# A change to a kernel

A Trainium2 kernel in Tile. Each change is traced through the code before it is run; then its result is given, and at the end why.

## The inputs

From the reference program:

~~~python
D_MODEL = 1024
BATCH = 1
SEQ = 512
DEPTH = 1
MEM_LEN = 256
EPS = 1e-6
BRANCH_WIDTH = 512
N_BRANCH = 3
A_WIDTH = BRANCH_WIDTH
A_HEADS = 8
A_HEAD_DIM = A_WIDTH // A_HEADS
A_CONV = 4
RG_C = 8.0
B_HEADS = 4
B_DK = BRANCH_WIDTH // B_HEADS
B_DV = BRANCH_WIDTH // B_HEADS
B_CONV = 4
B_CHUNK = 64
C_WIDTH = BRANCH_WIDTH
C_GROUP = 16
C_GROUPS = C_WIDTH // C_GROUP
C_STATE = 64
X_HEADS = 4
X_HEAD_DIM = D_MODEL // X_HEADS
D_FF = 3 * D_MODEL
FFN_CONV = 3
IN_SPLITS = (A_WIDTH, A_WIDTH,
             B_HEADS * B_DK, B_HEADS * B_DK,
             B_HEADS * B_DV, B_HEADS * B_DV,
             B_HEADS, B_HEADS,
             C_WIDTH,
             N_BRANCH * D_MODEL)
D_IN = sum(IN_SPLITS)
kernel_name = "hybrid_rglru_deltanet_s5_block"
~~~

The reference program's inputs, by name, type and shape:

~~~text
x: float32 [1, 512, 1024]
mem: float32 [1, 256, 1024]
mix_norm: float32 [1, 1024]
w_in: float32 [1, 1024, 6664]
b_gate: float32 [1, 3072]
a_conv_w: float32 [1, 4, 512]
a_conv_b: float32 [1, 512]
a_w_r: float32 [1, 8, 64, 64]
a_b_r: float32 [1, 512]
a_w_i: float32 [1, 8, 64, 64]
a_b_i: float32 [1, 512]
a_lam: float32 [1, 512]
b_conv_w: float32 [1, 4, 1536]
b_a_log: float32 [1, 4]
b_dt_bias: float32 [1, 4]
b_norm: float32 [1, 128]
c_lam_re: float32 [1, 32, 64]
c_lam_im: float32 [1, 32, 64]
c_log_dt: float32 [1, 32]
c_b_re: float32 [1, 32, 64, 16]
c_b_im: float32 [1, 32, 64, 16]
c_c_re: float32 [1, 32, 16, 64]
c_c_im: float32 [1, 32, 16, 64]
c_d: float32 [1, 512]
c_glu_w: float32 [1, 512, 512]
c_glu_b: float32 [1, 512]
w_branch: float32 [1, 3, 512, 1024]
w_out: float32 [1, 1024, 1024]
xa_norm: float32 [1, 1024]
mem_norm: float32 [1, 1024]
xa_w_q: float32 [1, 1024, 1024]
xa_w_kv: float32 [1, 1024, 2048]
xa_w_o: float32 [1, 1024, 1024]
ffn_norm: float32 [1, 1024]
ffn_w_up: float32 [1, 1024, 6144]
ffn_conv_w: float32 [1, 3, 6144]
ffn_conv_b: float32 [1, 6144]
ffn_w_down: float32 [1, 3072, 1024]
final_norm: float32 [1024]
~~~

## The kernel

This version passes the check below. Parts that the changes do not touch are left out, as marked.

~~~python
from contextlib import ExitStack
import numpy as np
import concourse.bass as bass
import concourse.tile as tile
from concourse import mybir
F32 = mybir.dt.float32
F32R = mybir.dt.float32r
AF = mybir.ActivationFunctionType
ALU = mybir.AluOpType
AX = mybir.AxisListType
EPS = 1e-6
GA_N = (2, 2, 0)
CH = 1.14
LV = 0.91
XW = 30.0
VW = 10.0
GW = 20.0
SPD = 30.0
NW = 20.0
MY = 8.0
RW = 9.69
IY = 1.6
VY = 2.41
RY = 2.6
M0 = 2.86
HY = 2.79
HRW = 4.0
TY = 2.4
NS, NP, WB = 18, 2, 3
WARM = 4
XA, GA, Q_, K_, V_, Z_ = 0, 4, 8, 12, 16, 20
def weight_order():
    o = [("uc", t) for t in range(4)]
    for b in (K_, Q_, V_):
        o += [("in", b + t) for t in range(4)]
        if b == Q_:
            o.insert(-3, ("ba",))
    for t in range(4):
        o += [("in", XA + t), ("in", GA + t)]
        if t == 1:
            o += [("in", Z_ + t) for t in range(4)]
    for br in (0, 2, 1):
        gt = lambda mp: [("gate", br * 8 + 2 * mp), ("gate", br * 8 + 2 * mp + 1)]
        ahead = GA_N[br]
        first = [k for mp in range(ahead) for k in gt(mp)]
        if br == 1:
            o += [("wk", m) for m in range(8)]
            o += [("wv", c, kp) for c in range(2) for kp in range(4)]
        o += first
        if br == 2:
            o += [("glu", 0), ("glu", 1)]
        for mp in range(4):
            o += (gt(mp) if mp >= ahead else []) + [("br", br, mp)]
    o += [("out", m) for m in range(8)]
    o += [("wq", m) for m in range(8)]
    o += [("wo", m) for m in range(8)]
    for half in range(2):
        for i in range(12 * half, 12 * half + 12):
            o += [("up", i), ("up", 24 + i)]
        if half == 0:
            o += [("down", mp, t) for mp in range(4) for t in range(3)]
        else:
            o += [("dn9", t) for t in range(9)] + [("dn3", t) for t in range(3)]
    return o
ORDER = weight_order()
class Layout:
    def __init__(self, items):
        self.off = {}
        n = 0
        for name, w in items:
            self.off[name] = (n, w)
            n += w
        self.n = n
PAR = Layout([
    ("g_mix", 8), ("g_xa", 8), ("g_mem", 8), ("g_ffn", 8), ("g_fin", 8),
    ("b_gate", 24), ("a_cw", 16), ("a_cb", 4), ("a_br", 4), ("a_bi", 4), ("a_lam", 4),
    ("b_cw", 48), ("b_alog", 4), ("b_dtb", 4), ("b_norm", 1),
    ("c_d", 4), ("glu_b", 4), ("f_cw", 144), ("f_cb", 48),
    ("lam_re", 32), ("lam_im", 32), ("log_dt", 32),
])
CST = Layout([("ident", 128), ("ones", 128), ("triu", 128), ("pm", 128), ("nm", 128),
              ("q32", 64)])
class Kern:
    def __init__(self, ctx, tc, ap):
        self.tc, self.nc, self.ap = tc, tc.nc, ap
        self.sd = tc.nc.sync
        p = lambda name, bufs=1, **k: ctx.enter_context(tc.tile_pool(name=name, bufs=bufs, **k))
        self.cpool = p("const")
        self.raw = p("raw", 3)
        self.whi = p("whi", WB)
        self.wlo = p("wlo", WB)
        self.slots = p("slots", NS)
        self.tmp = p("tmp", 10)
        self.small = p("small", 2)
        self.ps = p("psm", 4, space=bass.MemoryType.PSUM)
        self.pd = p("psd", 4, space=bass.MemoryType.PSUM)
        self.dr = p("dram", 1, space=bass.MemoryType.DRAM)
        self.wi = 0
        self.dma_i = 0
        self.split_i = 0
        self.rawt, self.wt = {}, {}
        self.gens = []
    def slot(self, name, dt=F32):
        return self.slots.tile([128, 2048], dt, tag="slot", name=name)
    def t512(self, name, dt=F32):
        return self.tmp.tile([128, 512], dt, tag="t", name=name)
    def psm(self, name):
        return self.ps.tile([128, 512], F32, tag="m", name=name)
    def psd(self, name):
        return self.pd.tile([128, 512], F32, tag="d", name=name)
    def par(self, name):
        o, w = PAR.off[name]
        return self.P[:, o:o + w]
    def cst(self, name):
        o, w = CST.off[name]
        return self.C[:, o:o + w]
    def act(self, out, in_, func=AF.Copy, **k):
        return self.nc.scalar.activation(out=out, in_=in_, func=func, **k)
    def tt(self, out, a, b, op, eng=None):
        return (eng or self.nc.vector).tensor_tensor(out=out, in0=a, in1=b, op=op)
    def ts(self, out, a, s1, s2=None, op0=ALU.mult, op1=None, eng=None):
        e = eng or self.nc.vector
        if op1 is None:
            return e.tensor_scalar(out=out, in0=a, scalar1=s1, scalar2=None, op0=op0)
        return e.tensor_scalar(out=out, in0=a, scalar1=s1, scalar2=s2, op0=op0, op1=op1)
    def stt(self, out, a, s, b, op0, op1):
        return self.nc.vector.scalar_tensor_tensor(out=out, in0=a, scalar=s, in1=b, op0=op0, op1=op1)
    def mm(self, out, lhsT, rhs, start, stop):
        return self.nc.tensor.matmul(out, lhsT=lhsT, rhs=rhs, start=start, stop=stop)
    def tr(self, out, in_):
        return self.nc.tensor.transpose(out, in_, self.cst("ident"))
    def start(self, g):
        e = [g, 0.0]
        self.gens.append(e)
        return e
    def pump(self, us):
        for e in list(self.gens):
            e[1] -= us
            while e[1] <= 0:
                try:
                    e[1] += next(e[0]) or 2.6
                except StopIteration:
                    self.gens.remove(e)
                    break
    def drain(self, e):
        while e in self.gens:
            self.pump(1.3)
    def mms(self, ps, ws, xs, first=True, last=True, pump=True):
        nk = len(ws)
        us = 0.216 * ps.shape[-1] / 512
        acc = 0.0
        for k in range(nk):
            for q, (l, r) in enumerate(self.passes(ws[k], xs[k])):
                self.mm(ps, l, r, first and k == 0 and q == 0, last and k == nk - 1 and q == 2)
            acc += 3 * us
            if pump and acc > 1.2:
                self.pump(acc)
                acc = 0.0
        if pump and acc:
            self.pump(acc)
    def mms3(self, ps, w, e, x, first, last):
        p = self.passes([z[:, e * 128:(e + 1) * 128] for z in w], x)
        for q, (l, r) in enumerate(p):
            self.mm(ps, l, r, first and q == 0, last and q == 2)
    def w_dma(self, upto):
        while self.dma_i < min(upto, len(ORDER)):
            i = self.dma_i
            t = self.raw.tile([128, 1024], F32, tag="raw", name=f"raw{i}")
            self.nc.sync.dma_start(out=t, in_=self.ap["wts"][i])
            self.rawt[i] = t
            self.dma_i += 1
    def w_split(self, upto):
        while self.split_i < min(upto, len(ORDER)):
            i = self.split_i
            self.w_dma(i + 1)
            r = self.rawt.pop(i)
            h = self.whi.tile([128, 1024], F32R, tag="hi", name=f"whi{i}")
            l = self.wlo.tile([128, 1024], F32R, tag="lo", name=f"wlo{i}")
            self.act(h, r)
            self.tt(l, r, h, ALU.subtract)
            self.wt[i] = (h, l)
            self.split_i += 1
    def wnext(self, key, ahead=WB - 1):
        i = self.wi
        assert ORDER[i] == key, (ORDER[i], key)
        self.wi += 1
        self.w_split(i + 1 + ahead)
        self.w_dma(self.split_i + 1)
        return self.wt.pop(i)
    @staticmethod
    def passes(w, x):
        (wh, wl), (xh, xl) = w, x
        return [(wh, xh), (wh, xl), (wl, xh)]
    def group(self, keys, xs, n=512, late=1, pump=True, kouter=False):
        nk = len(xs)
        out = []
        ws = [self.wnext(k, ahead=max(0, WB - len(keys))) for k in keys] if len(keys) > 1 else None
        pss = [self.psm(f"ps_{keys[0][0]}") for _ in keys]
        segs = [range(0, nk - late), range(nk - late, nk)] if len(keys) > 1 else [range(nk)]
        if kouter:
            segs = [range(k, k + 1) for k in range(nk)]
        for seg in segs:
            for j, key in enumerate(keys):
                w = ws[j] if ws else self.wnext(key)
                self.mms(pss[j][:, :n], [[t[:, k * 128:(k + 1) * 128] for t in w] for k in seg],
                         [xs[k] for k in seg], seg[0] == 0, seg[-1] == nk - 1, pump)
        return pss
    def split(self, hi, lo, src, scale=1.0):
        if isinstance(scale, float) and scale == 1.0:
            ins = self.act(hi, src)
            self.tt(lo, src, hi, ALU.subtract)
        else:
            ins = self.act(hi, src, scale=scale)
            self.stt(lo, src, scale, hi, ALU.mult, ALU.subtract)
        return ins
    def kx(self, name):
        t = [self.slot(f"{name}{i}") for i in range(2)]
        self.xs = t
        return [t[k // 4][:, (k % 4) * 512:(k % 4 + 1) * 512] for k in range(8)]
    def kslots(self, name, nk=8, n=512, dt=F32R):
        per = 2048 // n
        hs = [self.slot(f"{name}h{i}", dt) for i in range((nk + per - 1) // per)]
        ls = [self.slot(f"{name}l{i}", dt) for i in range((nk + per - 1) // per)]
        v = lambda s, k: s[k // per][:, (k % per) * n:(k % per + 1) * n]
        return [(v(hs, k), v(ls, k)) for k in range(nk)]
    def sumsq(self, acc, k, x, nk, n=512, apart=0, eng=None, pin=False):
        s = acc if k == 0 else self.t512("sq")[:, :n]
        ins = self.act(s, x, AF.Square)
        if pin:
            self.pin(ins)
        if k > 0 and k < nk - apart:
            self.tt(acc, acc, s, ALU.add, eng)
        return s
    def rstd(self, parts, n=512, bc=True, name="r", copy=True, pin=False):
        nt = n // 128
        ps = self.psd("ssp")
        for i, a in enumerate(parts):
            for t in range(nt):
                self.mm(ps[:, t:t + 1], a[:, t * 128:(t + 1) * 128], self.cst("ones")[:, 0:1],
                        i == 0 and t == 0, i == len(parts) - 1 and t == nt - 1)
        rt = self.small.tile([128, 4], F32, tag="rt", name="rt")
        self.act(rt[:, :nt], ps[:, :nt], AF.Sqrt, scale=1.0 / 1024, bias=self.eps)
        ins = self.nc.vector.reciprocal(out=rt[:, :nt], in_=rt[:, :nt])
        if pin:
            self.tc.keep_in_program_order(ins)
        if not bc:
            return rt, None
        return rt, self.bcast_rows(rt[:, :nt], name, copy)
    def bcast_rows(self, rt, name, copy=True):
        nt = rt.shape[1]
        dg = self.t512("diag")
        dv = dg[:, :nt * 128].rearrange("p (t c) -> p t c", t=nt)
        self.tt(dv, self.cst("ident").unsqueeze(1).to_broadcast([128, nt, 128]),
                rt.unsqueeze(2).to_broadcast([128, nt, 128]), ALU.mult)
        ps = self.psd("rbp")
        self.mm(ps[:, :nt * 128], self.cst("ones"), dg[:, :nt * 128], True, True)
        if not copy:
            return ps[:, :nt * 128]
        rb = self.small.tile([128, 512], F32, tag="rb", name="rb", bufs=1)
        self.act(rb[:, :nt * 128], ps[:, :nt * 128])
        return rb
    def run(self):
        nc = self.nc
        cp = self.cpool
        self.P = cp.tile([128, PAR.n], F32, name="par")
        self.C = cp.tile([128, CST.n], F32, name="cst")
        x = self.kx("x")
        self.eps = cp.tile([128, 1], F32, name="eps")
        xin = self.ap["xT"]
        w01 = [self.raw.tile([128, 1024], F32, tag="raw", name=f"raw{i}") for i in range(2)]
        nc.sync.dma_start(out=x[0], in_=xin[:, 0])
        nc.scalar.dma_start(out=self.P, in_=self.ap["par"])
        for k in (1, 3):
            nc.scalar.dma_start(out=x[k], in_=xin[:, k])
        for k in range(0, 8, 2):
            if k:
                nc.sync.dma_start(out=x[k], in_=xin[:, k])
            c = slice(k * 128, k * 128 + 256)
            for i in range(2):
                nc.sync.dma_start(out=w01[i][:, c], in_=self.ap["wts"][i, :, c])
            if k > 2:
                nc.sync.dma_start(out=x[k + 1], in_=xin[:, k + 1])
        self.dma_i = 2
        nc.sync.dma_start(out=self.C, in_=self.ap["cst"])
        z = self.t512("z")
        nc.vector.memset(z, 0.0)
        self.act(z[:, 511:], z[:, 510:511])
        ps = self.psd("warm")
        for i in range(WARM):
            self.mm(ps[:, :256], z[:, :128], z[:, :256], True, True)
        nc.vector.memset(self.eps, EPS)
        self.pads = []
        for i in range(NP):
            t = cp.tile([128, 515], F32, name=f"pad{i}")
            nc.vector.memset(t[:, 0:3], 0.0)
            self.pads.append(t)
        self.padi = 0
        par5 = self.s5_params()
        next(par5)
        xg = self.kslots("xg")
        acc = self.t512("acc")
        hl = [(self.whi.tile([128, 1024], F32R, tag="hi", name=f"whi{i}"),
               self.wlo.tile([128, 1024], F32R, tag="lo", name=f"wlo{i}")) for i in range(2)]
        for k in range(8):
            self.pin(self.split(*xg[k], x[k], self.par("g_mix")[:, k:k + 1]))
            if k % 2 == 0:
                c = slice(k * 128, k * 128 + 256)
                for i in range(2):
                    self.pin(self.split(hl[i][0][:, c], hl[i][1][:, c], w01[i][:, c]))
        self.wt = {0: hl[0], 1: hl[1]}
        self.split_i = 2
        for k in range(3):
            self.sumsq(acc, k, x[k], 8, pin=k == 0)
        pss = self.group([("uc", 0), ("uc", 1)], xg, kouter=True, pump=False)
        for k in range(3, 8):
            self.sumsq(acc, k, x[k], 8, pin=k == 3)
        pss += self.group([("uc", 2)], xg, pump=False)
        rt, rb = self.rstd([acc])
        self.mixer(x, xg, rb, pss, par5)
    def conv(self, ps, taps, nt, bias, out, rb=None):
        t = self.pads[self.padi % NP]
        self.padi += 1
        if rb is None:
            self.act(t[:, 3:], ps)
        else:
            self.tt(t[:, 3:], ps, rb, ALU.mult)
        if bias is None:
            self.act(out, t[:, 3:], AF.Copy, scale=taps[:, nt - 1:nt])
        else:
            self.act(out, t[:, 3:], AF.Identity, scale=taps[:, nt - 1:nt], bias=bias)
        for j in range(nt - 1):
            o = 3 - (nt - 1) + j
            self.stt(out, t[:, o:o + 512], taps[:, j:j + 1], out, ALU.mult, ALU.add)
    def mixer(self, x, xg, rb, pss, par5):
        nc = self.nc
        cp = self.cpool
        bcw = self.par("b_cw")
        self.sub_done = self.dgates_done = self.s5_done = self.br0_done = self.z_done = False
        self.mg = None
        self.uperm = self.slot("uperm")
        def s5_delta():
            yield from par5
            yield from self.s5()
            self.s5_done = True
        self.start(s5_delta())
        for i in range(4):
            ps = pss[i] if i < 3 else self.group([("uc", i)], xg)[0]
            nrj = lambda a: a.rearrange("p (n r j) -> p n r j", r=2, j=4)
            self.tt(self.uperm[:, i * 512:(i + 1) * 512].rearrange("p (j r n) -> p n r j", r=2, j=4), nrj(ps), nrj(rb), ALU.mult)
        h = self.kslots("h")
        for k in range(8):
            tk = self.t512("ht")
            self.stt(tk, x[k], self.par("g_mix")[:, k:k + 1], rb, ALU.mult, ALU.mult)
            self.split(*h[k], tk)
        self.kraw, self.qraw, self.vraw = self.slot("kraw"), self.slot("qraw"), self.slot("vraw")
        def qkv_evac(ps, t, rb=None):
            dst, h = {K_: self.kraw, Q_: self.qraw, V_: self.vraw}[t // 4 * 4], t % 4
            a = self.t512("cv")
            w = t - Q_
            self.conv(ps, bcw[:, w * 4:w * 4 + 4], 4, None, a, rb)
            self.act(dst[:, h * 512:(h + 1) * 512], a, AF.Silu)
        for t in list(range(K_, K_ + 4)) + list(range(Q_, Q_ + 4)) + list(range(V_, V_ + 4)):
            early = K_ <= t < K_ + 3
            ps = self.group([("in", t)], xg if early else h)[0]
            qkv_evac(ps, t, rb if early else None)
            if t == K_ + 3:
                self.wg = [cp.tile([128, 256], F32, name=f"wg{i}") for i in range(2)]
                for i in range(2):
                    self.wg_dma(i)
            if t == Q_:
                wh, wl = self.wnext(("ba",))
                w3, l3 = (z.rearrange("p (k c) -> p k c", k=8) for z in (wh, wl))
                self.act(w3[:, :, 8:16], l3[:, :, 8:16])
                pb = self.psd("pba")
                for k in range(8):
                    for q in range(2):
                        self.mm(pb[:16], w3[:, k, :16], h[k][q], k == 0 and q == 0, k == 7 and q == 1)
                    self.pump(0.43)
                bt = self.t512("bt")[0:16]
                self.act(bt, pb[0:16])
                pt = self.psd("pbt")
                for c in range(4):
                    self.nc.tensor.transpose(pt[:, c * 16:c * 16 + 16], bt[:, c * 128:(c + 1) * 128], self.cst("ident")[0:16, 0:16])
                self.ba = cp.tile([128, 4, 8], F32, name="ba")
                p3 = pt[:, :64].rearrange("p (c s j) -> p c s j", c=4, s=2)
                self.act(self.ba, p3[:, :, 0])
                self.tt(self.ba, self.ba, p3[:, :, 1], ALU.add)
                self.start(self.delta_gates())
        side = self.start(self.delta())
        self.ya = self.kslots("ya", 4)
        xfga = self.slot("xfga")
        rgs = []
        for i in range(4):
            ps = self.group([("in", XA + i)], h)[0]
            if i >= 2:
                self.drain(rgs[i - 2])
            xf, ga = (xfga[:, (2 * (i % 2) + z) * 512:(2 * (i % 2) + z + 1) * 512] for z in range(2))
            self.conv(ps, self.par("a_cw")[:, i * 4:i * 4 + 4], 4, self.par("a_cb")[:, i:i + 1], xf)
            ps = self.group([("in", GA + i)], h)[0]
            self.act(ga, ps, AF.Gelu_apprx_tanh)
            rgs.append(self.start(self.rglru(i, xf, ga)))
            if i == 1:
                self.z = self.slot("z")
                for j in range(4):
                    ps = self.group([("in", Z_ + j)], h)[0]
                    self.act(self.z[:, j * 512:(j + 1) * 512], ps, AF.Silu)
                self.z_done = True
        hbg = cp.tile([128, 24], F32, name="hbg")
        self.gs(hbg, self.par("b_gate"), 0.5)
        macc = [self.slot("macc0"), self.slot("macc1")]
        mv = lambda m: macc[m // 4][:, (m % 4) * 512:(m % 4 + 1) * 512]
        tga = self.slot("tga")
        def gates(br, mp):
            tg = []
            for j in range(2):
                m = 2 * mp + j
                ps = self.group([("gate", br * 8 + m)], h)[0]
                u = tga[:, m * 512:(m + 1) * 512] if br == 0 and m < 4 else self.t512("gu")
                self.act(u, ps, AF.Tanh, scale=0.5, bias=hbg[:, br * 8 + m:br * 8 + m + 1])
                tg.append(u)
            return tg
        for br in (0, 2, 1):
            tgs = [gates(br, mp) for mp in range(GA_N[br])] if br != 1 else []
            if br == 0:
                for g in rgs:
                    self.drain(g)
                y = self.ya
            elif br == 2:
                while not self.s5_done:
                    self.pump(1.3)
                self.glu()
                self.br0_done = True
                mem = self.start(self.mem_prep())
                y = self.yc
            else:
                while self.mg is None:
                    self.pump(1.3)
                self.mem_keys(mem)
                self.mem_values()
                tgs = [gates(br, mp) for mp in range(GA_N[1])]
                self.drain(side)
                y = self.yb
                msp = self.kslots("msp")
            for mp in range(4):
                tg = tgs[mp] if mp < len(tgs) else gates(br, mp)
                w = self.wnext(("br", br, mp))
                for j in range(2):
                    m = 2 * mp + j
                    ps = self.psm("psb")
                    self.mms(ps, [[t[:, (j * 4 + k) * 128:(j * 4 + k + 1) * 128] for t in w] for k in range(4)], y)
                    if br == 0:
                        self.stt(mv(m), tg[j], 1.0, ps, ALU.add, ALU.mult)
                    else:
                        t = self.t512("pr")
                        self.stt(t, tg[j], 1.0, ps, ALU.add, ALU.mult)
                        self.stt(mv(m), t, 0.5 if br == 2 else 1.0, mv(m), ALU.mult, ALU.add)
                    if br == 1:
                        self.split(*msp[m], mv(m))
        self.x = self.kx("x1")
        self.residual("out", msp, 0.5, "g_xa", first=True)
        self.attention()
    def residual(self, key, xs, scale, gname, first=False):
        acc = self.t512("acc2")
        xg = None
        groups = [[0, 1]] + [[m] for m in range(2, 8)]
        for g in groups:
            pss = self.group([(key, m) for m in g], xs, pump=False)
            for m, ps in zip(g, pss):
                if first:
                    x0 = self.t512("x0")
                    self.nc.sync.dma_start(out=x0, in_=self.ap["xT"][:, m])
                else:
                    x0 = self.x[m]
                self.stt(self.x[m], ps, scale, x0, ALU.mult, ALU.add)
                if xg is None:
                    xg = self.kslots("xg")
                self.split(*xg[m], self.x[m], self.par(gname)[:, m:m + 1])
                self.sumsq(acc, m, self.x[m], 8)
        self.xg, self.acc = xg, acc
    def delta(self):
        nc = self.nc
        sm = lambda name, w, dt=F32: self.cpool.tile([128, w], dt, name=name)
        hv = lambda t, h: t[:, h * 512:(h + 1) * 512]
        un = lambda t, h, n: t[:, h * 512 + n * 128:h * 512 + n * 128 + 128]
        u4 = lambda t: t.rearrange("p (n c) -> p n c", n=4)
        vtok = self.vraw
        ss = sm("ss", 32)
        for ti, (src, dst) in enumerate(((self.kraw, None), (self.qraw, None), (self.vraw, vtok))):
            for h in range(4):
                ps = self.psd("trp")
                for n in range(4):
                    self.tr(ps[:, n * 128:(n + 1) * 128], un(src, h, n))
                yield 0.5
                if ti < 2:
                    jk = self.t512("junk")
                    for n in range(4):
                        c = slice(n * 128, (n + 1) * 128)
                        self.act(jk[:, c], ps[:, c], AF.Square,
                                 accum_out=ss[:, ti * 16 + h * 4 + n:ti * 16 + h * 4 + n + 1])
                if ti == 2:
                    self.act(hv(dst, h), ps)
        rk, rq, nrk, br, nbr = (sm(n, 16) for n in ("rk", "rq", "nrk", "bvr", "nbr"))
        self.act(ss, ss, AF.Sqrt, bias=self.eps)
        nc.vector.reciprocal(out=ss, in_=ss)
        rk = ss[:, 0:16]
        self.ts(rq, ss[:, 16:32], 128 ** -0.5)
        self.ts(nrk, rk, -1.0)
        while not self.dgates_done:
            yield
        beta, g, gc = self.dg
        self.tt(br, beta, rk, ALU.mult)
        self.tt(nbr, br, nrk, ALU.mult)
        while not self.s5_done:
            yield
        ktok = self.slot("ktok")
        keT, qeT, kdec = self.kraw, self.qraw, ktok
        nA, qk = self.slot("nA"), self.slot("qk")
        Rl, gt, kd = sm("Rl", 16), sm("gt", 16), sm("kd", 16)
        Rs = self.slot("R")
        self.sd.dma_start(out=Rs, in_=self.gcd.rearrange("u c -> (u c)").partition_broadcast(128))
        yield RW
        for h in range(4):
            pt = self.psd("trk")
            for n in range(4):
                self.tr(pt[:, n * 128:(n + 1) * 128], un(self.kraw, h, n))
            R = E = hv(Rs, h)
            D, DT = self.t512("D"), self.t512("DT")
            gcb = gc[:, h * 4:h * 4 + 4].unsqueeze(2).to_broadcast([128, 4, 128])
            self.tt(u4(DT), u4(R), gcb, ALU.subtract)
            self.tt(u4(D), u4(DT), self.cst("pm").unsqueeze(1).to_broadcast([128, 4, 128]), ALU.add)
            self.tt(u4(DT), u4(DT), self.cst("nm").unsqueeze(1).to_broadcast([128, 4, 128]), ALU.add)
            self.act(Rl[:, h * 4:h * 4 + 4], R[:, 127::128])
            self.act(E, R, AF.Exp)
            self.act(D, D, AF.Exp, scale=-1.0)
            self.act(DT, DT, AF.Exp)
            pk, pq = self.psd("pk"), self.psd("pq")
            for n in range(4):
                c = slice(n * 128, (n + 1) * 128)
                self.mm(pk[:, c], un(self.kraw, h, n), un(self.kraw, h, n), True, True)
                self.mm(pq[:, c], un(self.kraw, h, n), un(self.qraw, h, n), True, True)
            yield 0.5
            for n in range(4):
# ... lines 543 to 551 left out
        dA = self.dr.tile([16, 4, 32, 32], F32, name="dA")
        dX = self.dr.tile([2, 16, 4, 32, 16], F32, name="dX")
# ... lines 554 to 580 left out
        X = self.slot("X")
# ... lines 582 to 587 left out
        Z = self.Zi = self.slot("Zi")
# ... lines 589 to 596 left out
        for gi in range(2):
# ... lines 598 to 603 left out
            Q = self.t512("Qt")
# ... lines 605 to 623 left out
        for gi in range(2):
# ... lines 625 to 629 left out
            Q = self.t512("Qt")
# ... lines 631 to 644 left out
        S = None
        vt = lambda n: vtok.rearrange("p (h n c) -> p h n c", h=4, n=4)[:, :, n, :]
        for n in range(4):
# ... lines 648 to 670 left out
            for h in range(4):
                c = slice(h * 128, (h + 1) * 128)
                if S is not None:
                    self.mm(po[:, c], un(qeT, h, n), S[:, c], True, False)
                self.mm(po[:, c], un(qk, h, n), vn[:, c], S is None, True)
            yield CH
            if n < 3:
# ... lines 678 to 684 left out
                S = Sn
# ... lines 686 to 693 left out
        self.tt(o3, o3, rqn, ALU.mult)
        self.act(oss, oss, AF.Sqrt, scale=1.0 / 128, bias=self.eps)
        nc.vector.reciprocal(out=oss, in_=oss)
        self.tt(o3, o3, rqn, ALU.mult)
# ... lines 698 to 713 left out
    def gt(self, out, a, b, op):
        return self.pin(self.nc.gpsimd.tensor_tensor(out=out, in0=a, in1=b, op=op))
    def gs(self, out, a, s1, s2=None, op0=ALU.mult, op1=None):
        return self.pin(self.ts(out, a, s1, s2, op0, op1, eng=self.nc.gpsimd))
    def gz(self, out, v=0.0):
        return self.pin(self.nc.gpsimd.memset(out, v))
    def pin(self, ins):
        self.tc.keep_in_program_order(ins)
        return ins
    def exp(self, out, x, k, r, e):
        M = 12582912.0
# ... lines 725 to 740 left out
    def delta_gates(self):
        sm = lambda name, w: self.cpool.tile([128, w], F32, name=name)
# ... lines 743 to 745 left out
        bv = lambda t: t.rearrange("p (h n) -> p h n", h=4)
        self.act(bv(beta), ba[:, :, 0:4].rearrange("p c h -> p h c"), AF.Tanh, scale=0.5)
        self.gs(xs[:, 16:20], self.par("a_lam"), -1.0)
        self.gs(t[:, 20:24], self.par("b_alog"), 1.0)
# ... lines 750 to 758 left out
        yield SPD
        self.pin(self.nc.vector.reciprocal(out=s, in_=s))
        self.gt(s, s, t[:, w], ALU.mult)
        self.gt(s2, s, s, ALU.mult)
# ... lines 763 to 787 left out
        self.gcd = self.dr.tile([16, 128], F32, name="gcd")
# ... lines 789 to 791 left out
    def wg_dma(self, i):
        self.sd.dma_start(out=self.wg[i % 2], in_=self.ap["wrg"][i])
    def rglru(self, i, xf, ga):
# ... lines 795 to 804 left out
        t, u, a, b = (self.t512(f"rg{q}") for q in range(4))
        self.act(t, pr, AF.Tanh, scale=0.5, bias=self.hbr[:, c])
        self.act(b, pi, AF.Tanh, scale=0.5, bias=self.hbi[:, c])
        self.act(a, t, AF.Exp, scale=self.n4[:, c], bias=self.n4[:, c])
        self.act(u, t, AF.Tanh, scale=self.s4[:, c], bias=self.s4[:, c])
        self.act(t, a, AF.Square)
        self.stt(b, b, 1.0, xf, ALU.add, ALU.mult)
        yield 2.6
        self.stt(u, t, 1.0, u, ALU.add, ALU.mult)
        self.act(u, u, AF.Sqrt, scale=0.25)
        nc.vector.memset(u[:, 0:1], 0.5)
        yield 2.6
# ... lines 817 to 821 left out
    def s5_params(self):
# ... lines 823 to 825 left out
        def sm(w):
            o = _o[0]
            _o[0] += w
            assert _o[0] <= 2048
            return s5p[:, o:o + w]
        self.s5P = self.cpool.tile([128, 304], F32, name="s5P")
        self.BC = self.slot("BC")
        lr, li, ld = self.par("lam_re"), self.par("lam_im"), self.par("log_dt")
        W = 32
# ... lines 835 to 840 left out
        M = 12582912.0
# ... lines 842 to 851 left out
        yield 0
        self.sd.dma_start(out=self.BC, in_=self.ap["bc"])
        self.pin(self.act(tnh, x, AF.Tanh, scale=0.5))
        self.pin(self.act(sn, r, AF.Sin))
        self.pin(self.act(hs, r, AF.Sin, scale=0.5))
        gt(hs, hs, hs, ALU.mult)
        gs(hs, hs, 2.0)
# ... lines 859 to 863 left out
        AR, AI = sm(5 * W), sm(5 * W)
# ... lines 865 to 870 left out
        def cmul(outr, outi, xr, xi, yr, yi, n):
            v = lambda t: t[:, :n * W].rearrange("p (t g) -> p t g", t=n)
            b = lambda t: t.unsqueeze(1).to_broadcast([128, n, W])
            gt(v(T1), xr, b(yr), ALU.mult)
            gt(v(T2), xi, b(yi), ALU.mult)
            gt(outr, v(T1), v(T2), ALU.subtract)
            gt(v(T1), xr, b(yi), ALU.mult)
            gt(v(T2), xi, b(yr), ALU.mult)
            gt(outi, v(T1), v(T2), ALU.add)
# ... lines 880 to 886 left out
        yield 14
        self.pin(nc.vector.reciprocal(out=dn, in_=dn))
        gt(t1, ar1, lr, ALU.mult)
        gt(t2, ai, li, ALU.mult)
# ... lines 891 to 896 left out
        FR, FI = sm(4 * W), sm(4 * W)
# ... lines 898 to 936 left out
    def s5_tables(self):
        gt, gs = self.gt, self.gs
        u_re, u_im, rho = (self.s5P[:, 256 + 16 * z:272 + 16 * z] for z in range(3))
        rot = self.slot("rot")
        C, S = (t.rearrange("p (q m) -> p q m", q=16) for t in (rot[:, :1024], rot[:, 1024:]))
        self.s5R = (C, S, rho)
        self.gz(C[:, :, 0], 1.0)
        self.gz(S[:, :, 0], 0.0)
        gs(C[:, :, 1], u_re, 1.0)
        gs(S[:, :, 1], u_im, 1.0)
        self.s5_double(1, 16, gt)
    def s5_double(self, n, top, tt):
        C, S, _ = self.s5R
        K1, K2 = (self.t512(z).rearrange("p (q m) -> p q m", q=16) for z in ("k1", "k2"))
        while n < top:
            w = min(n, 63 - n)
            a, b = slice(1, w + 1), slice(n + 1, n + w + 1)
            bc = lambda t: t[:, :, n:n + 1].to_broadcast([128, 16, w])
            k1, k2 = K1[:, :, :w], K2[:, :, :w]
            tt(k1, C[:, :, a], bc(C), ALU.mult)
            tt(k2, S[:, :, a], bc(S), ALU.mult)
            tt(C[:, :, b], k1, k2, ALU.subtract)
            tt(k1, C[:, :, a], bc(S), ALU.mult)
            tt(k2, S[:, :, a], bc(C), ALU.mult)
            tt(S[:, :, b], k1, k2, ALU.add)
            n += w
    def s5(self):
# ... lines 964 to 967 left out
        ud = self.dr.tile([32, 16, 4, 128], F32, name="ud")
# ... lines 969 to 971 left out
        Q1, Q2 = self.s5Q
        self.act(CC[up], CC[up], scale=-1.0)
        yield 6
        U = self.slot("U")
# ... lines 976 to 982 left out
        G = self.s5G
# ... lines 984 to 996 left out
        for e in range(5):
# ... lines 998 to 1018 left out
            if e > 0:
# ... lines 1020 to 1023 left out
                ta, tb = (self.t512(n).rearrange("p (o q n) -> p o q n", o=2, q=4) for n in ("wa", "wb"))
                bc = lambda c: c.unsqueeze(3).to_broadcast([128, 2, 4, 64])
                b2 = lambda v: v.unsqueeze(1).to_broadcast([128, 2, 4, 64])
                self.tt(ta, bc(c4[:, :, 0, q4]), b2(ve[:, 0, q4]), ALU.mult)
                self.tt(tb, bc(c4[:, :, 1, q4]), b2(ve[:, 1, q4]), ALU.mult)
                self.tt(ta, ta, tb, ALU.add)
                for i in range(2):
                    self.tt(wd[:, i, q4], ta[:, i], pn[i][:, 1], ALU.add)
            yield VY
        F = [self.slot("F0"), self.slot("F1")]
        for t in F:
            self.gz(t, 0.0)
        kd = self.dr.tile([16, 32, 4, 16], F32, name="kd5")
# ... lines 1037 to 1041 left out
        T = self.slot("T")
# ... lines 1043 to 1067 left out
        for n, top in ((16, 32), (32, 63)):
            self.s5_double(n, top, lambda *a: self.pin(self.tt(*a)))
            yield TY
        C, S, rho = self.s5R
        fl = lambda t: t.rearrange("p q m -> p (q m)")
        for e in range(4):
# ... lines 1074 to 1076 left out
            D = self.t512("D5")[:, :256].rearrange("p (q m) -> p q m", q=4)
# ... lines 1078 to 1095 left out
        Y = T
        yd = self.dr.tile([32, 16, 4, 128], F32, name="yd")
        for e in range(4):
            q4 = slice(4 * e, 4 * e + 4)
            H = [self.t512(f"H{i}") for i in range(2)]
            h4 = [t.rearrange("p (q r n) -> p r q n", q=4, r=2) for t in H]
            ta, tb = (self.t512(n).rearrange("p (o q n) -> p o q n", o=2, q=4)[:, :, :, :63] for n in ("ha", "hb"))
            bc = lambda i: c4[:, :, i, q4].unsqueeze(3).to_broadcast([128, 2, 4, 63])
            b2 = lambda i: wd[:, i, q4, :63].unsqueeze(1).to_broadcast([128, 2, 4, 63])
            self.tt(ta, bc(0), b2(0), ALU.mult)
            self.tt(tb, bc(1), b2(1), ALU.mult)
            self.tt(ta, ta, tb, ALU.add)
            for o in range(2):
# ... lines 1109 to 1114 left out
            for u in range(4):
                c = slice((4 * e + u) * 128, (4 * e + u + 1) * 128)
                d = slice(u * 128, (u + 1) * 128)
                self.mm(ps[:, d], F[0][:, c], H[0][:, d], True, False)
                self.mm(ps[:, d], F[1][:, c], H[1][:, d], False, False)
                self.mm(ps[:, d], T[:, c], U[:, c], False, True)
                yield 0.65
            self.act(Y[:, e * 512:(e + 1) * 512], ps)
# ... lines 1123 to 1144 left out
    def glu(self):
        hb = self.cpool.tile([128, 4], F32, name="hglu")
        self.gs(hb, self.par("glu_b"), 0.5)
        yc = self.kslots("yc", 4)
        for mp in range(2):
            w = self.wnext(("glu", mp))
            for j in range(2):
# ... lines 1152 to 1154 left out
                t, y = self.t512("gl"), self.t512("yg")
                self.act(t, ps, AF.Tanh, scale=0.5, bias=hb[:, m:m + 1])
                self.tt(y, *self.ygs[m], ALU.add)
                self.stt(t, t, 1.0, y, ALU.add, ALU.mult)
# ... lines 1159 to 1162 left out
    def mem_keys(self, mem):
        self.ks = self.kslots("ks", 8, 256)
        for m in range(8):
            ps = self.group([("wk", m)], self.mg, n=256)[0]
            self.drain(mem)
            t = self.t512("kt")[:, :256]
            self.tt(t, ps[:, :256], self.rbm[:, :256], ALU.mult)
            self.split(*self.ks[m], t)
# ... lines 1171 to 1188 left out
    def attention(self):
        nc = self.nc
        x1g, acc = self.xg, self.acc
        ks = self.ks
        vh, vl = self.vs
        rt, _ = self.rstd([acc], bc=False)
        sc16 = self.small.tile([128, 4], F32, tag="sc16", name="sc16")
        self.ts(sc16, rt, 1.0 / 16)
        qs, os_ = {}, {}
        nmx, sums = (self.cpool.tile([128, 16], F32, name=n) for n in ("nmx", "sums"))
        def two(name):
            t = self.slot(name, F32R)
            c = lambda i: t[:, i * 512:(i + 1) * 512]
            return [(c(0), c(1)), (c(2), c(3))]
        def head(h):
            pt = [self.psd(f"ptr{i}") for i in range(2)]
            probs = []
            for tp in range(2):
# ... lines 1207 to 1219 left out
                for t2 in range(2):
                    t = tp * 2 + t2
                    self.act(e[:, t2 * 256:(t2 + 1) * 256], ps[:, t2 * 256:(t2 + 1) * 256], AF.Exp,
                             scale=sc16[:, t:t + 1], bias=nmx[:, i0 + t2:i0 + t2 + 1],
                             accum_out=sums[:, i0 + t2:i0 + t2 + 1])
                nc.vector.reciprocal(out=sums[:, i0:i0 + 2], in_=sums[:, i0:i0 + 2])
# ... lines 1226 to 1261 left out
    def ffn(self):
        nc = self.nc
        xg, acc = self.xg, self.acc
        fw, fb = self.par("f_cw"), self.par("f_cb")
        for half in range(2):
            act = self.kslots("act", 12)
            for i in range(12 * half, 12 * half + 12):
                if i == 0:
                    pss = self.group([("up", 0), ("up", 24)], xg, pump=False)
                    _, self.rb = self.rstd([acc])
                else:
                    pss = [self.group([("up", t)], xg, pump=False)[0] for t in (i, 24 + i)]
                uu = []
                for ps, t in zip(pss, (i, 24 + i)):
                    u = self.t512("fu")
                    self.conv(ps, fw[:, t * 3:t * 3 + 3], 3, fb[:, t:t + 1], u, self.rb)
                    uu.append(u)
                self.act(uu[0], uu[0], AF.Gelu_apprx_tanh)
# ... lines 1280 to 1307 left out
        def products(th, order):
            for m, k in order:
                self.mms3(v(th, m), ws[k], m, [t[:, half[th]] for t in act[9 + k]],
                          k == 0 and m % 2 == 0, k == 2 and m % 2 == 1)
        def add(th, ms):
            parts = [accs[th]]
            for m in ms:
                xm = self.x[m][:, half[th]]
                self.tt(xm, v(th, m), xm, ALU.add)
                s = self.sumsq(accs[th], m, xm, 8, 256, apart=1 + th, eng=nc.gpsimd)
                if m >= 7 - th:
                    parts.append(s)
                self.act(xm, xm, scale=self.par("g_fin")[:, m:m + 1])
            return parts
        def out(th, rb, ms, pin=False):
            for m, n in ms:
                xm = self.xs[m // 4].rearrange("p (m n) -> p m n", m=4)[:, m % 4:m % 4 + n, half[th]]
                ins = self.tt(xm, xm, rb.unsqueeze(1).to_broadcast([128, n, 256]), ALU.mult)
                if pin:
                    self.tc.keep_in_program_order(ins)
                nc.sync.dma_start(out=self.ap["out"][:, m:m + n, half[th]], in_=xm)
        dummy = self.small.tile([128, 4], F32, tag="rt", name="dummy")
        self.tc.keep_in_program_order(self.act(dummy[:, :1], self.eps, AF.Sqrt))
        products(0, [(m, k) for k in range(3) for m in range(8)])
        parts = add(0, range(8))
        products(1, [(m, k) for m in range(4) for k in range(3)])
        add(1, range(4))
        banks[1] += [self.psm("psdn") for _ in range(2)]
        _, rb0 = self.rstd(parts, n=256, copy=False)
        out(0, rb0, ((0, 2), (2, 2), (4, 2)))
        products(1, [(m, k) for m in range(4, 8) for k in range(3)])
        rt, _ = self.rstd(add(1, range(4, 8)), n=256, bc=False, pin=True)
        rb1 = self.bcast_rows(rt[:, :2], "r", copy=False)
        out(0, rb0, ((6, 2),), True)
        out(1, rb1, ((0, 1), (1, 1), (2, 2), (4, 2), (6, 2)))
    def mem_prep(self):
# ... lines 1344 to 1347 left out
        mg = [tuple(sl[k // 4][:, (2 * (k % 4) + z) * 256:(2 * (k % 4) + z + 1) * 256] for z in range(2)) for k in range(8)]
        acc = self.t512("macc")[:, :256]
        ms = [self.t512("mem") for _ in range(4)]
        for i, m in enumerate(ms):
            nc.scalar.dma_start(out=m, in_=self.ap["memT"][:, i * 512:(i + 1) * 512])
        yield MY
        for k in range(8):
            xk = ms[k // 2][:, k % 2 * 256:(k % 2 + 1) * 256]
            ins = self.split(*mg[k], xk, self.par("g_mem")[:, k:k + 1])
            if k == 0:
                self.tc.keep_in_program_order(ins)
            self.sumsq(acc, k, xk, 8, 256)
            if k % 2:
                yield 1.0
        self.gz(self.Zi[:, :1])
        self.mg = mg
        rt, _ = self.rstd([acc], n=256, bc=False)
        yield RY
        rb = self.bcast_rows(rt[:, :2], "rm")
        self.rtm = self.cpool.tile([128, 2], F32, name="rtm")
        self.rbm = self.cpool.tile([128, 256], F32, name="rbm")
        nc.vector.tensor_copy(self.rtm, rt[:, :2])
        nc.vector.tensor_copy(self.rbm, rb[:, :256])
def body(tc, ap):
    with ExitStack() as ctx:
        Kern(ctx, tc, ap).run()
# ... lines 1374 to 1377 left out
    def lt(w, c0, k0=0, nk=8):
        return w[k0 * 128:(k0 + nk) * 128, c0:c0 + 128].reshape(nk, 128, 128).transpose(1, 0, 2)
# ... lines 1380 to 1421 left out
    def put(name, a):
        o, w = CST.off[name]
        c[:, o:o + w] = a
# ... lines 1425 to 1433 left out
def host_arrays(inputs):
    inputs = {k: np.asarray(v) for k, v in inputs.items()}
    par = np.zeros((128, PAR.n), np.float32)
    def put(name, a):
        o, w = PAR.off[name]
        par[:, o:o + w] = np.asarray(a).reshape(128, w)
# ... lines 1440 to 1453 left out
    put("b_alog", np.tile(inputs["b_a_log"][0], (128, 1)))
    put("b_dtb", np.tile(inputs["b_dt_bias"][0], (128, 1)))
# ... lines 1456 to 1460 left out
    put("lam_re", np.tile(inputs["c_lam_re"][0].T, (2, 1)))
    put("lam_im", np.tile(inputs["c_lam_im"][0].T, (2, 1)))
    put("log_dt", np.tile(inputs["c_log_dt"][0], (128, 1)))
# ... lines 1464 to 1468 left out
    two = lambda a: np.tile(a.reshape(64, 512), (2, 1))
    c_re, c_im = inputs["c_c_re"][0], inputs["c_c_im"][0]
    cc = np.concatenate([c.transpose(2, 0, 1).reshape(64, 512) for c in (c_re, c_im)], axis=0)
    cs = [c.reshape(16, 2, 16, 64).transpose(1, 3, 0, 2).reshape(128, 256) for c in (c_re, c_im)]
    bc = np.concatenate([two(inputs["c_b_re"][0].transpose(1, 0, 2)), two(inputs["c_b_im"][0].transpose(1, 0, 2)), cc] + cs, axis=1)
    tr = lambda a: np.ascontiguousarray(a.T.reshape(8, 128, -1).transpose(1, 0, 2))
    return {
# ... lines 1476 to 1480 left out
        "wrg": np.ascontiguousarray(wrg.transpose(2, 0, 1, 3)).reshape(4, 128, 256),
        "bc": np.ascontiguousarray(bc),
    }
def kernel(**inputs):
    import concourse.bacc as _bacc
    from concourse.bass_utils import run_bass_kernel_spmd as _run
    arrays = host_arrays(inputs)
    nc = _bacc.Bacc("TRN2", target_bir_lowering=False, num_devices=1, dynamic_dma_scratch_size=4096)
    ap = {n: nc.dram_tensor(n, a.shape, F32, kind="ExternalInput").ap() for n, a in arrays.items()}
    ap["out"] = nc.dram_tensor("out", (128, 8, 512), F32, kind="ExternalOutput").ap()
    with tile.TileContext(nc, schedule_with_timeline_sim=True) as tc:
        body(tc, ap)
    r = _run(nc, [arrays], core_ids=[0])
    o = r.results[0]["out"]
    return np.ascontiguousarray(o.transpose(1, 0, 2).reshape(1024, 512).T).reshape(1, 512, 1024)
~~~

## The check

Each version is built for the chip and then run in the instruction-level simulator with its race detector on. The run must end, and the outputs must be finite and agree with the reference within bounds. A version can fail by a data race, a semaphore race, a deadlock, NaN or inf, wrong values, a read of memory that it has not written, or a refusal by the build. The simulator fills memory that was never written with NaN and refuses most reads of bytes that still belong to an earlier tile. Tile gives a tile its slot at its first write; tiles of one tag take their slots in the order in which the code first writes them, while other ready work may be reordered; a deadlock over slots is found when the kernel is built. The race detector takes semaphore waits and drains, with what follows from them, as order. Queue order serves between TensorE's matmuls and transposes, except in the row-tile case below; on another engine it does not order a compute instruction's write after an earlier compute instruction's read, whatever the distance. It also counts as data races, when nothing orders them, two engines on one PSUM bank and 32-partition quadrant, reads included; two matmuls from different row tiles of one tiling mode into one bank and quadrant; and two Pool instructions in which different Q7 cores both read or both write the same 16 partitions, the cores being counted from each operand's start partition. A wait on an engine's compute instruction covers its earlier compute instructions. Most reads of SBUF or PSUM bytes last written under another tensor's name are refused, padding included.

## Change 1, to the kernel above

~~~diff
--- before.py
+++ after.py
@@ -231,7 +231,7 @@
         if k > 0 and k < nk - apart:
             self.tt(acc, acc, s, ALU.add, eng)
         return s
-    def rstd(self, parts, n=512, bc=True, name="r", copy=True, pin=False):
+    def rstd(self, parts, n=512, bc=True, name="r", copy=True, pin=False, then=None):
         nt = n // 128
         ps = self.psd("ssp")
         for i, a in enumerate(parts):
@@ -239,7 +239,9 @@
                 self.mm(ps[:, t:t + 1], a[:, t * 128:(t + 1) * 128], self.cst("ones")[:, 0:1],
                         i == 0 and t == 0, i == len(parts) - 1 and t == nt - 1)
         rt = self.small.tile([128, 4], F32, tag="rt", name="rt")
-        self.act(rt[:, :nt], ps[:, :nt], AF.Sqrt, scale=1.0 / 1024, bias=self.eps)
+        ins = self.act(rt[:, :nt], ps[:, :nt], AF.Sqrt, scale=1.0 / 1024, bias=self.eps)
+        if then:
+            then()
         ins = self.nc.vector.reciprocal(out=rt[:, :nt], in_=rt[:, :nt])
         if pin:
             self.tc.keep_in_program_order(ins)
@@ -315,7 +317,7 @@
         for k in range(3, 8):
             self.sumsq(acc, k, x[k], 8, pin=k == 3)
         pss += self.group([("uc", 2)], xg, pump=False)
-        rt, rb = self.rstd([acc])
+        rt, rb = self.rstd([acc], then=lambda: next(par5))
         self.mixer(x, xg, rb, pss, par5)
     def conv(self, ps, taps, nt, bias, out, rb=None):
         t = self.pads[self.padi % NP]
~~~

### Trace

1. The diff in order.
 - `rstd` signature: adds `then=None`; no buffer touched.
 - `rstd` body: binds the Sqrt result to `ins` and calls `then()` between the Sqrt into `rt` and the reciprocal. Any code run there is traced at that point, on ScalarE, Pool and the sync queue.
 - `run`: passes `then=lambda: next(par5)`, so one more segment of `s5_params` is traced before `mixer`. It touches tag "slot" (`BC`, the `s5p` area) and no printed PSUM tile.

2. The name `ins`. It first holds the Sqrt, then `ins = self.nc.vector.reciprocal(...)` rebinds it before `if pin:`. The instruction pinned with `pin=True` is still the reciprocal. The calls in `ffn`, `attention` and `mem_prep` pass no `then`, so the None test skips the call. Nothing changes there.

3. What the extra `next` traces. The first `next(par5)` stands before `xg = self.kslots("xg")`. The printed first yield is `yield 0`; lines 842 to 851 and others of this generator are left out. From `yield 0` the second call traces the `self.BC` DMA, pinned Tanh, Sin and Sin, Pool products on `hs`, the definition of `cmul`, and stops no later than `yield 14`. The generator is not exhausted, since code follows `yield 14`, so no StopIteration leaves the lambda.

4. Are the operands ready at the new place? `self.BC = self.slot("BC")` is created before `yield 0`, and `lr, li, ld` come from `self.P`, loaded by the scalar queue at the start of `run`. The local `x` and `r` are read right after `yield 0` in both versions, with nothing of `mixer` in their names. `self.sd` is set in `__init__`. No printed line of the segment reads `uperm`, `h` or `hbg`, which `mixer` makes. This closes for the printed lines.

5. Slots of tag "slot", 18 in all. Before the call the printed first writes are `x` 2 and `xg` 4 (two high, two low), plus the parameter area, 1. `BC` makes 8. It now precedes `uperm`, where formerly the first pump came in group `("uc", 3)`, after three pieces of `uperm` were written. On the printed lines the count is 9 with `uperm`, 13 with `h`, and 16 with `kraw`, `qraw`, `vraw`. On the printed lines both orders hold the same set when `h` is written, so there no early tile waits for one that a later instruction releases.

6. Pinned instructions. Could the pins form a cycle? Sqrt on ScalarE waits for the `ssp` matmuls, which wait for `acc`. The new pinned Tanh and Sin follow the pin at k == 3 in program order, and read parameter data rather than `rt`. The reciprocal needs only the Sqrt. Every edge points forward in the traced order, so no cycle forms. If the Sin instructions run first, only activation tables change; the Trainium skill's ScalarE page says the back end puts a load before each activation that needs one.

7. Memory ordering. `ssp` is written by TensorE and read by the Sqrt as before; the added segment names no PSUM. Pool operations go through `gt`, `gs` and `gz`, on full 128-partition views of the parameter area, so each Q7 core stays on its own partitions. Their reads after ScalarE writes of `sn`, `hs` and `tnh` are tracked tile accesses, as is the reuse of `hs`. The `BC` DMA writes its own tile, and later reads wait on it.

8. The remaining generator runs earlier. In `mixer`, `yield from par5` resumes after `yield 14`. Can `s5()` be traced before the last quarter of `uperm` is written? Group `("uc", 3)` traces eight k steps of 3 × 0.216 = 0.648, pumping 1.296 four times, 5.18 in total, before its `tt` into `uperm[:, 1536:2048]`. Formerly the first pump took 14 and left 12.7, so nothing more ran in that group. Now the first pump goes past `pin(reciprocal(dn))` toward the next yield.

9. Following that: if the tail yields 4 or more in sum, `s5()` is not entered in this group. Lines 898 to 936 are left out, and with them any yields of the tail; lines 969 to 971, where `ud` would be filled, are left out too. The printed lines neither show an early read of `uperm` nor exclude it. It remains a risk, not a finding.

10. Values. The same operations on the same operands are traced in the same order within `par5`; `rt` and `rb` come from unchanged arithmetic. No operand's engine, shape or dtype changes.

11. Weighing: no printed line yields a fault. The riskiest new access is the early first write of `BC`, closed by its free slot and its own `self.slot("BC")` before `yield 0`; the leftover doubt is the pump budget of step 8. The forecast is that the version passes.

Verdict before the run: it passes the check (chance of passing: 77 in 100).

### Result

The version deadlocked.

~~~text
DeadlockException: Deadlock detected!
Tile Zi_3012 (needed by I-3150, InstMemset from kernel.py::721) is waiting for a slot of tag 'slot' of pool 'slots' (bufs=18); all of that tag's slots are held by X_3002, hh0_494, hh1_495, hl0_496, hl1_497, kraw_530, ktok_2342, macc0_2082, macc1_2083, mg0_3029, mg1_3030, nA_2343, qk_2344, qraw_531, vraw_532, ych0_2768, ycl0_2769, z_1644.
Tile whi57_3571 (needed by I-3573, InstActivation from kernel.py::118) is waiting for a slot of tag 'hi' of pool 'whi' (bufs=3); all of that tag's slots are held by whi54_3315, whi55_3399, whi56_3468.
Tile psb_3527 (needed by I-3528, InstMatmult from kernel.py::129) is waiting for a slot of tag 'm' of pool 'psm' (bufs=4); all of that tag's slots are held by ps_gate_3314, ps_gate_3398, psb_3274, psb_3474.
Tile raw60_3704 (needed by I-3705, InstDMACopy from kernel.py::169) is waiting for a slot of tag 'raw' of pool 'raw' (bufs=3); all of that tag's slots are held by raw57_3472, raw58_3575, raw59_3636.
If the tiles on a line above must be live at the same time, raise bufs= for their tag or give some of them another tag.
  line 1493, in kernel: with tile.TileContext(nc, schedule_with_timeline_sim=True) as tc:
~~~

## Trying a fix

`Zi_3012` needs a nineteenth "slot" for pinned memset I-3150, likely `self.gz(self.Zi[:, :1])` in `mem_prep`. All 18 are held, including `mg0_3029`, `mg1_3030`, `ych0_2768` and `ycl0_2769`. Branch 2 must finish to release the `yc` pair, but `psb_3527` finds four undrained PSUM tiles. Likely their "t" results queue behind `delta` tiles needing `Zi`. The `whi57_3571` and `raw60_3704` lines follow from the stall.

`then=lambda: next(par5)` discards the yielded delay: formerly `pump` charged it before continuing `par5`. Now `s5_done`, and `delta` waiting on it, advance too early, up to 14 if that call reaches `yield 14`. Repair must keep the early segment but restore that charge. Charging it inside `s5_delta` restores interleaving for every consumer; enlarging the pool would not.

~~~diff
--- before.py
+++ after.py
@@ -318,5 +318,6 @@
             self.sumsq(acc, k, x[k], 8, pin=k == 3)
         pss += self.group([("uc", 2)], xg, pump=False)
-        rt, rb = self.rstd([acc], then=lambda: next(par5))
+        self.s5_wait = []
+        rt, rb = self.rstd([acc], then=lambda: self.s5_wait.append(next(par5)))
         self.mixer(x, xg, rb, pss, par5)
     def conv(self, ps, taps, nt, bias, out, rb=None):
@@ -342,4 +343,5 @@
         self.uperm = self.slot("uperm")
         def s5_delta():
+            yield self.s5_wait[0]
             yield from par5
             yield from self.s5()
~~~

The first pump of `s5_delta` now receives the delay that `par5` yielded, as in the passing kernel, so later generator segments return to their former places among the groups, and the doubt of step 8 goes too. Only the early segment stays moved. No tile or slot is added. The remaining risk is a scheduling or memory fault around the early `BC` and activation pins, hidden until now by the deadlock; passing is likely. Chance of passing: 88 in 100.

The patched version passed the check.

The patched version passes, so charging the discarded delay back inside `s5_delta` removes the deadlock for the check; it was not run on a chip. The early segment of `s5_params` stays, and only the head start that its lost budget gave the later segments is given up. The run does not prove which work held the PSUM tiles: that "t" results queue behind `delta` was a guess at left-out lines, marked likely, and the message names no tile of that tag. That the lost delay is 14 rests on left-out lines too; the patch charges whatever value the call returned.

## Why change 1 failed

The deciding rule, from the check's text, is that a slot is given at first write, in code order within a tag, and that a deadlock over slots is found when the kernel is built. Before the change `pump` itself made the second `next` and kept the delay it returned, which held `s5_done`, and `delta` behind it, at a place among the weight groups for which 18 slots were enough.

On a chip. The build stops while the instructions are being ordered, so no program exists and nothing reaches a chip.

The trace in hindsight. Step 5 stopped too soon. It counted slots only up to `kraw`, `qraw`, `vraw`, and its "no early tile waits for one that a later instruction releases" was checked for the opening of `mixer` alone. Step 8 had the real mechanism: "Formerly the first pump took 14 and left 12.7". Its four pumps of 1.296 are right. Step 9's bound of 4 is false: the fourth pump brings the total to 5.184 before the `tt`, and `pump` calls `next` whenever the budget is at or below zero, so the tail would have to yield more than 5.184 in sum to keep `s5()` out of this group.

Steps 8 and 9 followed the shift only to an early read of `uperm`, and step 11 called it leftover doubt. No step carried it on to `s5_done`, `delta` and `mem_prep`, although `while not self.s5_done` is printed and gates `ktok`, `nA`, `qk`, `R`, then `X` and `Zi`.

Step 6 considered pins near the new call, not a later pinned memset that needs a slot. Step 3 rightly said that the call stops no later than `yield 14`, but did not note that the returned value was lost. The patched version keeps that value in `s5_wait` and yields it first.

To carry over. When a paced generator is advanced by a bare `next`, check where its yielded cost goes, and follow the lost budget through every later generator it gates, counting the slots held there and what must run to release each.
